# A change to a kernel

A Trainium2 kernel in raw Bass. Each change is traced through the code before it is run; then its result is given, and at the end why.

## The inputs

From the reference program:

~~~python
D_MODEL = 1024
BATCH = 1
SEQ = 512
DEPTH = 2
DEC_BATCH = 8
DEC_SEQ = 4
PAST_LEN = 2048
PAGE_SIZE = 128
N_MIXERS = 2
N_ATTN_LAYERS = (DEPTH + 1) // 2
N_CONV_LAYERS = DEPTH // 2
HEAD_DIM = 64
N_HEADS = D_MODEL // HEAD_DIM
N_KV_HEADS = 4
GQA_GROUP = N_HEADS // N_KV_HEADS
WINDOW = 128
BLOCK = WINDOW
WIN_BUF = min(WINDOW, PAST_LEN)
CONV_WIDTH = 31
D_CONV = D_MODEL
N_GROUPS = 4
EXPERTS_PER_GROUP = 8
N_EXPERTS = N_GROUPS * EXPERTS_PER_GROUP
TOP_K_IN_GROUP = 2
D_EXPERT = D_MODEL // 4
EPS = 1e-6
NEG_INF = -1e30
kernel_name = 'hybrid_swa_sink_conformer_hmoe_step'
_drawn_inputs = setup_inputs
def setup_inputs(seed: int = 0) -> dict:
    key = jax.random.key(seed)
    ks = jax.random.split(key, 32)
    f32 = jnp.float32
    def nrm(k, shape, scale):
        return jax.random.normal(k, shape, f32) * scale
    qkv_out = (N_HEADS + 2 * N_KV_HEADS) * HEAD_DIM
    return {
        'x_prompt': nrm(ks[0], (BATCH, SEQ, D_MODEL), 1.0),
        'x_sample': nrm(ks[1], (DEC_BATCH, DEC_SEQ, D_MODEL), 1.0),
        'cache_k': nrm(ks[2], (N_ATTN_LAYERS, DEC_BATCH, WIN_BUF, N_KV_HEADS, HEAD_DIM), 1.0),
        'cache_v': nrm(ks[3], (N_ATTN_LAYERS, DEC_BATCH, WIN_BUF, N_KV_HEADS, HEAD_DIM), 1.0),
        'state_conv': nrm(ks[4], (N_CONV_LAYERS, DEC_BATCH, CONV_WIDTH - 1, D_CONV), 1.0),
        'w_qkv': nrm(ks[5], (N_ATTN_LAYERS, D_MODEL, qkv_out), D_MODEL ** -0.5),
        'w_o': nrm(ks[6], (N_ATTN_LAYERS, N_HEADS * HEAD_DIM, D_MODEL), (N_HEADS * HEAD_DIM) ** -0.5),
        'attn_sinks': nrm(ks[7], (N_ATTN_LAYERS, N_HEADS), 0.5),
        'w_pw1': nrm(ks[8], (N_CONV_LAYERS, D_MODEL, 2 * D_CONV), D_MODEL ** -0.5),
        'b_pw1': nrm(ks[9], (N_CONV_LAYERS, 2 * D_CONV), 0.02),
        'w_dw': nrm(ks[10], (N_CONV_LAYERS, CONV_WIDTH, D_CONV), CONV_WIDTH ** -0.5),
        'b_dw': nrm(ks[11], (N_CONV_LAYERS, D_CONV), 0.02),
        'conv_ln_g': 1.0 + nrm(ks[12], (N_CONV_LAYERS, D_CONV), 0.02),
        'conv_ln_b': nrm(ks[13], (N_CONV_LAYERS, D_CONV), 0.02),
        'w_pw2': nrm(ks[14], (N_CONV_LAYERS, D_CONV, D_MODEL), D_CONV ** -0.5),
        'b_pw2': nrm(ks[15], (N_CONV_LAYERS, D_MODEL), 0.02),
        'norm_mix_g': 1.0 + nrm(ks[16], (DEPTH, D_MODEL), 0.02),
        'norm_ffn_g': 1.0 + nrm(ks[17], (DEPTH, D_MODEL), 0.02),
        'w_group_router': nrm(ks[18], (DEPTH, D_MODEL, N_GROUPS), D_MODEL ** -0.5),
        'b_group_router': nrm(ks[19], (DEPTH, N_GROUPS), 0.01),
        'w_expert_router': nrm(ks[20], (DEPTH, D_MODEL, N_EXPERTS), D_MODEL ** -0.5),
        'b_expert_router': nrm(ks[21], (DEPTH, N_EXPERTS), 0.01),
        'w_gate': nrm(ks[22], (DEPTH, N_EXPERTS, D_MODEL, D_EXPERT), D_MODEL ** -0.5),
        'w_up': nrm(ks[23], (DEPTH, N_EXPERTS, D_MODEL, D_EXPERT), D_MODEL ** -0.5),
        'w_down': nrm(ks[24], (DEPTH, N_EXPERTS, D_EXPERT, D_MODEL), D_EXPERT ** -0.5),
        'final_norm_g': 1.0 + nrm(ks[25], (D_MODEL,), 0.02),
    }
def setup_inputs(seed=0):
    import zlib
    import numpy as np
    out = dict(_drawn_inputs(seed))
    spreads = {}
    factors = {}
    for name, (base, spread) in spreads.items():
        noise = np.random.default_rng([zlib.crc32(name.encode()), seed]).standard_normal(out[name].shape)
        drawn = base * np.exp(spread * noise) if base else spread * noise
        out[name] = jnp.asarray(drawn.astype(out[name].dtype))
    for name, factor in factors.items():
        out[name] = (out[name] * factor).astype(out[name].dtype)
    return out
~~~

## The kernel

This version passes the check below. Parts that the changes do not touch are left out, as marked.

~~~python
from contextlib import ExitStack
import numpy as np
import concourse.bass as bass
from concourse import mybir
from concourse.alu_op_type import AluOpType as ALU
F32 = mybir.dt.float32
F32R = mybir.dt.float32r
I32 = mybir.dt.int32
U32 = mybir.dt.uint32
ACT = mybir.ActivationFunctionType
AX_X = mybir.AxisListType.X
ds = bass.ds
P = 128
D = 1024
KT = D // P
NP, NB, NQ = 512, 8, 4
NS = NB * NQ
T = NP + NS
TH = T // 2
NT = 5
H, HKV, DH = 16, 4, 64
G4 = H // HKV
WIN = 128
CW = 31
HIST = CW - 1
SEG = HIST + NQ
UW = HIST + NP + NB * SEG
NG, EG, NE = 4, 8, 32
NR = NG + NE
F = 256
CAP = 64
# ... lines 32 to 44 left out
END_TAPS = 10
assert ACT_TAPS % 4 == 0
def rows_of(t):
    return P if t < 4 else NS
class Steps:
# ... lines 50 to 53 left out
    def done(self, ins):
        ins.then_inc(self.sem, 1)
        self.n += 1
# ... lines 57 to 66 left out
def hybrid_step(nc, x_prompt, x_sample, cache_k, cache_v, state_conv, w_qkv, w_o, attn_sinks,
# ... lines 68 to 72 left out
    def sb(name, shape, dt=F32):
        return ctx.enter_context(nc.sbuf_tensor(name, shape, dt))
# ... lines 75 to 82 left out
    with ctx:
        ps = ctx.enter_context(nc.psum_tensor("ps", [P, 8, 512], F32))
        x_T = sb("x_T", [P, KT, T])
        at = {}
        at["h_T"] = nc.sbuf_base
        h_T = sb("h_T", [P, KT, T])
        at["ring"] = nc.sbuf_base
        ring = sb("ring", [P, 3, 6144])
        wring = sb("wring", [P, 2, KT, P])
        at["A"] = nc.sbuf_base
        areaA = sb("areaA", [P, KT * T])
        at["B"] = nc.sbuf_base
        areaB = sb("areaB", [P, KT * UW])
        at["C"] = nc.sbuf_base
        areaC = sb("areaC", [P, KT * T])
        at["S"] = nc.sbuf_base
        areaS = sb("areaS", [P, 5120])
# ... lines 100 to 106 stand in the diff
        attn_cols = sb("attn_cols", [P, 144])
        rstd_row = sb("rstd_row", [P, T])
        v_rows = sb("v_rows", [P, NT, 256])
        idx = sb("idx", [P, 12], U32)
        half_col = small[:, 150:151]
        h_rows = nc.dram_tensor("h_rows", [T, D], F32, kind="Internal").ap()
# ... lines 113 to 115 left out
        def halves(name, shape, area, first=0):
            return nc.alloc_sbuf_tensor_at(name, shape, F32R, offset=at[area] + 4 * first)
        w_halves_C = halves("w_halves_C", [P, 2, 2, KT, P], "C")
        w_halves_A = halves("w_halves_A", [P, 2, 2, KT, P], "A")
        back_operand = (halves("x_high", [P, KT, T], "h_T")[:, :, :], halves("x_low", [P, KT, T], "B", 2048)[:, :, :])
        h_flat = h_T[:, :, :].rearrange("p k t -> p (k t)")
        c_T = areaA[:, :].rearrange("p (k t) -> p k t", t=T)
        state_rows = areaA[0:4 * HIST, 0:2048].rearrange("p (i n) -> p i n", i=2)
        eps_col = small[:, 0:1]
        alibi = areaB[:, 0:H * 256].rearrange("p (h s) -> p h s", h=H)
# ... lines 126 to 130 left out
        NK = WIN + NS
# ... lines 132 to 135 left out
        half = lambda a: a.rearrange("p (c t) -> p c t", c=2)
# ... lines 137 to 146 left out
        def first_columns(sp, name, w, at):
            columns_landed[name] = [nc.alloc_semaphore(f"{name}_weights_landed{s}") for s in range(2)]
            for s in range(2):
                sp.dma_start(wring[:, s], columns(w, at[s])).then_inc(columns_landed[name][s], 16)
        gateup_landed, down_landed = {}, {}
        route_landed = {}
        b_rows = small[:, 84:84 + NR]
# ... lines 154 to 161 left out
        def attention_stage():
# ... lines 163 to 212 left out
            squared, rooted, inverted, diag_ready = sem("mix_squared"), sem("mix_rooted"), sem("mix_inverted"), sem("mix_diag_ready")
# ... lines 214 to 258 left out
            with nc.Block() as block:
                @block.sync
                def _(sp):
                    for t in range(NT):
                        src = x_prompt2[t * P:(t + 1) * P, :] if t < 4 else x_sample2
                        sp.dma_start(x_in[0:rows_of(t), t, :], src).then_inc(x_landed[t], 16)
# ... lines 265 to 292 left out
                    sp.dma_start(w_route[:, :, 0:NG], w_group_router[0].rearrange("(k p) g -> p k g", p=P)).then_inc(route_landed[0], 16)
                    sp.dma_start(w_route[:, :, NG:NR], w_expert_router[0].rearrange("(k p) g -> p k g", p=P)).then_inc(route_landed[0], 16)
                    sp.dma_start(b_rows[:, 0:NG], b_group_router[0:1, :].to_broadcast([P, NG])).then_inc(route_landed[0], 16)
                    sp.dma_start(b_rows[:, NG:NR], b_expert_router[0:1, :].to_broadcast([P, NE])).then_inc(route_landed[0], 16)
# ... lines 297 to 308 left out
                @block.gpsimd
                def _(gp):
                    c = Steps(gp, const_step)
                    c.done(gp.memset(ident[:, :], 0.0))
# ... lines 313 to 319 stand in the diff
                    c.done(gp.memset(small[0:CAP, 150:151], 0.0))
                    c.done(gp.affine_select(ident[:, :], ident[:, :], [[-1, P]], ALU.not_equal, 1.0,
                                            base=0, channel_multiplier=1))
                    c.link(gp.affine_select(before[:, :], ones[:, :], [[1, P]], ALU.is_gt, 0.0,
                                            base=0, channel_multiplier=-1))
                    gp.wait_ge(v_ready, 1)
                    a = Steps(gp, tables)
                    a.link(gp.iota(dist, [[-1, 2 * P]], base=WIN, channel_multiplier=1,
                                   allow_small_or_imprecise_dtypes=True))
                    a.link(gp.affine_select(dist, dist, [[-1, 2 * P]], ALU.is_ge, HIDE, base=WIN, channel_multiplier=1))
                    a.link(gp.affine_select(dist, dist, [[1, 2 * P]], ALU.is_gt, HIDE, base=0, channel_multiplier=-1))
                    for h in range(H):
                        a.done(gp.tensor_scalar(alibi[:, h, :], dist, -8.0 * 2.0 ** (-8.0 * (h + 1) / H), None, ALU.mult))
                    d = Steps(gp, masks)
                    d.done(gp.iota(s_dist[:, 0:WIN], [[-1, WIN]], base=WIN, channel_multiplier=0,
                                   allow_small_or_imprecise_dtypes=True))
                    d.done(gp.iota(s_dist[:, WIN:NK], [[0, NB], [-1, NQ]], base=0, channel_multiplier=0,
# ... lines 337 to 341 left out
                    d.done(gp.tensor_scalar(hidden[:, 0:WIN], s_dist[:, 0:WIN], float(WIN), HIDE, ALU.is_ge, ALU.mult))
                    d.link(gp.tensor_scalar(hidden[:, WIN:NK], s_dist[:, WIN:NK], 0.0, HIDE, ALU.is_lt, ALU.mult))
                    d.link(gp.tensor_tensor(s_dist, s_dist, hidden, ALU.add))
                    d.done(gp.tensor_copy(s_bias[:, :, 0:WIN], s_dist[:, 0:WIN].unsqueeze(1).to_broadcast([P, NB, WIN])))
                    d.link(gp.tensor_copy(s_bias[:, :, WIN:NK], s_dist[:, WIN:NK].unsqueeze(1).to_broadcast([P, NB, NS])))
                    for t in range(NQ):
                        view = s_bias[:, :, WIN:NK].rearrange("p b (c t) -> p b c t", t=NQ)[:, :, :, t]
                        d.done(gp.affine_select(view, view, [[1, NB], [-1, NB]], ALU.is_equal, HIDE,
                                                base=0, channel_multiplier=0))
# ... lines 351 to 354 left out
                def _(pe):
# ... lines 356 to 428 left out
                    def score(j, hf):
# ... lines 430 to 434 left out
                        for n in (2 * hf, 2 * hf + 1):
                            for a in range(2):
                                lo = DH * a
# ... lines 438 to 440 left out
                    def turn(j, n):
                        pe.wait_ge(normed, 4 * j + n + 1)
                        after(pe, probs_kept, 4 * j + n - 1)
                        for a in range(2):
                            for c in halves_of(n):
                                mm = pe.transpose(turned_bank(n)[:, a, c, :], probs[:, j % 2, n, a, c * P:(c + 1) * P], ident[:, :])
                        mm.then_inc(probs_turned, 1)
# ... lines 448 to 459 left out
                    def sample_scores():
                        pe.wait_ge(q_kept, 8)
                        pe.wait_ge(k_kept, 2)
                        for b in range(NB):
                            for new in range(2):
                                for g in range(HKV):
                                    lo, m = DH * (g % 2), g // 2
                                    q = s_q_new[lo:lo + DH, b].rearrange("p k t -> p (k t)")
                                    keys = k_T[lo:lo + DH, m, NP:T] if new else s_keys_T[lo:lo + DH, b, m, :]
                                    at = slice(WIN, NK) if new else slice(0, WIN)
# ... lines 470 to 566 left out
                def _(act):
                    rows = [(V_MIX, norm_mix_g), (V_FFN, norm_ffn_g), (V_BA, b_pw1.rearrange("l (a n) -> (l a) n", a=2)),
                            (V_BDW, b_dw), (V_LNG, conv_ln_g), (V_LNB, conv_ln_b), (V_BPW2, b_pw2), (V_DW, w_dw[0])]
                    for at, src in rows:
                        act.dma_start(vals[at:at + src.shape[0], :], src).then_inc(vals_landed, 16)
                    def take(t):
                        r, b = rows_of(t), 2 * (t % 3)
                        act.wait_ge(x_turned, t + 1)
                        nc.scalar.activation(x_T[:, :, t * P:t * P + r],
                                             ps[:, b:b + 2, :].rearrange("p b (k t) -> p (b k) t", t=P)[:, :, 0:r],
                                             ACT.Copy).then_inc(x_kept, 1)
                    def x_highs(t):
                        r = rows_of(t)
                        act.wait_ge(x_gain_done, t + 1)
                        nc.scalar.activation(x_high[:, :, t * P:t * P + r], x_gained[:, t % 2, :, 0:r], ACT.Copy).then_inc(x_high_done, 1)
                    def high(i):
# ... lines 583 to 585 left out
                        nc.scalar.activation(w[:, s, 0], wring[:, s], ACT.Copy).then_inc(w_high[s], 1)
# ... lines 587 to 595 left out
                    nc.scalar.activation(v_halves[:, 0], w_v, ACT.Copy).then_inc(v_high, 1)
# ... lines 597 to 604 left out
                    nc.scalar.activation(rstd_row[:, 0:NP], ps[:, 6, :], ACT.Copy).then_inc(rstd_kept, 1)
                    nc.scalar.activation(rstd_row[:, NP:T], ps[:, 7, 0:NS], ACT.Copy).then_inc(rstd_kept, 1)
# ... lines 607 to 615 left out
                    for r in range(4):
                        act.wait_ge(keys_turned, r + 1)
                        nc.scalar.activation(s_keys_T[:, 2 * r:2 * r + 2].rearrange("p b m s -> p (b m s)"), ps[:, 6 + r % 2, :],
                                             ACT.Copy).then_inc(keys_kept, 1)
# ... lines 620 to 632 left out
                    def keep(j, n):
# ... lines 634 to 637 left out
                        nc.scalar.activation(p_T[:, i % 3, :, c:2, :], turned_bank(n)[:, :, c:2, :], ACT.Copy).then_inc(probs_kept, 1)
                    def keep_out_high(j):
                        act.wait_ge(mixed, 4 * j + 4)
                        nc.scalar.activation(o_high[:, j, 0:NP], ps[:, 6, :], ACT.Copy).then_inc(o_high_done, 1)
# ... lines 642 to 667 left out
                    nc.scalar.activation(s_p_T.rearrange("p b r -> p (b r)"), ps[:, 2:4, :].rearrange("p c n -> p (c n)"),
                                         ACT.Copy).then_inc(s_kept, 1)
                    act.wait_ge(s_o_kept, HKV)
                    nc.scalar.activation(o_high[:, :, NP:T], s_o, ACT.Copy).then_inc(s_o_high, 1)
                    for n in range(KT):
# ... lines 673 to 677 left out
                        nc.scalar.activation(sq[:, n % 2, :], x_T[:, n, :], ACT.Square).then_inc(x_squared, 1)
                @block.vector
                def _(v):
# ... lines 681 to 683 left out
                    def gain(t):
# ... lines 685 to 687 left out
                        v.tensor_tensor(x_gained[:, t % 2, :, 0:r], x_T[:, :, t * P:t * P + r],
                                        chan[:, :, V_MIX:V_MIX + 1].to_broadcast([P, KT, r]), ALU.mult).then_inc(x_gain_done, 1)
                    def x_lows(t):
                        r = rows_of(t)
                        v.wait_ge(x_high_done, t + 1)
                        at = slice(t * P, t * P + r)
# ... lines 694 to 710 left out
                    v.reciprocal(rstd_cols, rstd_cols).then_inc(inverted, 1)
                    v.wait_ge(inverted, 1)
# ... lines 713 to 723 left out
                    def keep_q(j):
# ... lines 725 to 727 left out
                        v.tensor_tensor(half(q_T[:, j % 2, :]), ps[:, 0:2, 0:TH], half(rstd_row[:, :]), ALU.mult).then_inc(norm_step, 1)
                        v.wait_ge(norm_step, j + 1)
                        v.tensor_copy(s_q_new[:, :, j, :], q_T[:, j % 2, NP:T].rearrange("p (b t) -> p b t", b=NB)).then_inc(q_kept, 1)
# ... lines 731 to 810 left out
                    for a in range(2):
                        v.tensor_tensor(o_twice[:, :, a, :], ps[:, 7, :].rearrange("p (b d) -> p b d", d=DH),
                                        s_inv.unsqueeze(2).to_broadcast([P, NB, DH]), ALU.mult).then_inc(s_normed, 1)
                    v.wait_ge(s_o_turned, 1)
                    spread_out = ps[:, 2:4, :].rearrange("p c (b r) -> p (c b) r", r=P)
                    for g in range(HKV):
                        lo, m = DH * (g % 2), g // 2
# ... lines 818 to 821 left out
                    v.tensor_tensor(o_low[:, :, NP:T], s_o, o_high[:, :, NP:T].bitcast(F32), ALU.subtract).then_inc(s_o_ready, 1)
# ... lines 823 to 832 left out
        std, rstd = areaS[:, 0:T], areaS[:, T:2 * T]
        def norm_stage(name, prefetch=None):
            sq = areaS[:, 2 * T:4 * T].rearrange("p (b t) -> p b t", b=2)
            squared, used, rooted = sem(name + "_squared"), sem(name + "_used"), sem(name + "_rooted")
            with nc.Block() as block:
# ... lines 838 to 842 left out
                def _(act):
                    for k in range(KT):
                        if k >= 2:
                            act.wait_ge(used, k - 1)
                        nc.scalar.activation(sq[:, k % 2, :], x_T[:, k, :], ACT.Square).then_inc(squared, 1)
# ... lines 848 to 870 left out
        class Columns:
# ... lines 872 to 878 left out
            def high(self, act, s, n):
                act.wait_ge(self.landed[s], self.step * n + self.step)
                after(act, self.projected[s], n)
                nc.scalar.activation(self.w[:, s, 0], wring[:, s], ACT.Copy).then_inc(self.high_ready[s], 1)
# ... lines 883 to 885 left out
            def x_high(self, source, k):
                nc.scalar.activation(self.x[0][:, k, :], source[:, k, :], ACT.Copy).then_inc(self.x_high_ready, 1)
# ... lines 888 to 911 left out
        def project_back_stage(name, w, w_halves, operand, norm, offset, l, rows_stored, stores):
# ... lines 913 to 918 left out
            inverted, scaled, out = sem(f"{name}_inverted"), sem(f"{name}_scaled"), sem(f"{name}_operand_ready")
            route_landed[l], route_scaled[l] = sem(f"route_weights_landed{l}"), sem(f"route_weights_scaled{l}")
            with nc.Block() as block:
                @block.sync
                def _(sp):
                    sp.dma_start(w_route[:, :, 0:NG], w_group_router[l].rearrange("(k p) g -> p k g", p=P)).then_inc(route_landed[l], 16)
                    sp.dma_start(w_route[:, :, NG:NR], w_expert_router[l].rearrange("(k p) g -> p k g", p=P)).then_inc(route_landed[l], 16)
                    sp.dma_start(b_rows[:, 0:NG], b_group_router[l:l + 1, :].to_broadcast([P, NG])).then_inc(route_landed[l], 16)
                    sp.dma_start(b_rows[:, NG:NR], b_expert_router[l:l + 1, :].to_broadcast([P, NE])).then_inc(route_landed[l], 16)
# ... lines 928 to 940 left out
                def _(pe):
# ... lines 942 to 949 left out
                    def turn(n):
                        for s in range(2):
                            pe.wait_ge(added[s], n)
                            cols.multiply(pe, s, n)
                            sums(2 * n + s - 2, s, isinstance(n, int) and n == 1 and s == 0, False)
# ... lines 955 to 960 left out
                def _(v):
                    if norm:
                        v.reciprocal(ln_std, ln_std).then_inc(inverted, 1)
                    if norm:
                        v.wait_ge(inverted, 1)
# ... lines 966 to 1008 left out
        def conv_stage():
# ... lines 1010 to 1017 left out
            inverted, scaled = sem("mix1_inverted"), sem("mix1_scaled")
# ... lines 1019 to 1035 left out
            with nc.Block() as block:
# ... lines 1037 to 1046 left out
                def _(pe):
# ... lines 1048 to 1061 left out
                    def taps(k, b, early, final=False):
# ... lines 1063 to 1070 left out
                        if final:
                            pe.wait_ge(end_diag_ready, END_TAPS)
                            for j in range(END_TAPS):
                                at = CW - END_TAPS + j
# ... lines 1075 to 1103 left out
                def _(act):
# ... lines 1105 to 1135 left out
                    for j in range(END_TAPS):
                        at = V_DW + CW - END_TAPS + j
                        nc.scalar.activation(end_diag[:, j, :], ident[:, :], ACT.Copy, scale=chan[:, 7, at:at + 1]).then_inc(end_diag_ready, 1)
                    multiply(7, False)
                @block.vector
                def _(v):
                    v.reciprocal(rstd, std).then_inc(inverted, 1)
                    v.wait_ge(inverted, 1)
# ... lines 1144 to 1231 left out
        def layernorm_stage():
# ... lines 1233 to 1242 left out
            with nc.Block() as block:
                @block.tensor
                def _(pe):
# ... lines 1246 to 1251 left out
                    for k in range(KT):
                        pe.wait_ge(squared, k + 1)
                        for c in range(2):
                            mm = pe.matmul(ps[:, 2 + c, 0:TH], ones[:, :], sq[:, k % 2, c * TH:(c + 1) * TH],
# ... lines 1256 to 1258 left out
                def _(v):
                    v.tensor_copy(fresh_T.rearrange("p k (b t) -> p k b t", b=NB), u_seg[:, :, :, HIST:SEG]).then_inc(fresh_ready, 1)
                    for k in range(KT):
                        v.scalar_tensor_tensor(half(c_T[:, k, :]), ps[:, 0:2, 0:TH], -1.0 / D, half(c_T[:, k, :]),
# ... lines 1263 to 1274 left out
                def _(act):
# ... lines 1276 to 1281 left out
                    nc.scalar.activation(half(ln_std), ps[:, 2:4, 0:TH], ACT.Sqrt, scale=1.0 / D, bias=eps_col).then_inc(rooted, 1)
                    act.wait_ge(rooted, 1)
        area_route = areaS[:, :]
        off = [0]
        def part(n):
            off[0] += n
            return area_route[:, off[0] - n:off[0]]
# ... lines 1289 to 1297 stand in the diff
        g_exp, g_hot, g_rev = part(NT * NG).rearrange("p (t g) -> p t g", t=NT), part(NT * NG).rearrange("p (t g) -> p t g", t=NT), part(NE)
        counts, over, fullest_hot, most, spill, fullest = part(NE), part(2 * NE), part(NE), part(1), part(1), part(1)
        spill_int, fullest_int = part(1).bitcast(I32), part(1).bitcast(I32)
        assert off[0] <= 5120, off[0]
        final_gain, final_gain_landed = areaC[:, 3 * D:4 * D], nc.alloc_semaphore("final_gain_landed")
        rows_in = areaC[:, 0:RING * HALF].rearrange("p (s n) -> p s n", s=RING)
        rows_T = areaB[:, 0:2048].rearrange("p (s j r) -> p s j r", s=RING, j=4)
        rows_out = areaB[:, 2048:4096].rearrange("p (s n) -> p s n", s=RING)
        gateup = areaB[:, 4096:5120].rearrange("p (s f) -> p s f", s=RING)
        gated = areaB[:, 5120:5632].rearrange("p (s k r) -> p s k r", s=RING, k=2)
# ... lines 1308 to 1315 stand in the diff
            steps.link(v.scalar_tensor_tensor(pairs, number, -1.0, fars, ALU.add, ALU.add))
            steps.link(v.tensor_scalar(fars, pairs, float(T), -float(T), ALU.is_ge, ALU.mult))
            steps.link(v.tensor_tensor(toks, pairs, fars, ALU.add))
            steps.link(v.tensor_scalar(toks, toks, 2.0, half_col, ALU.mult, ALU.add))
            steps.link(v.tensor_scalar(pairs, pairs, 2.0, half_col, ALU.mult, ALU.add))
        TABLE_STEPS = 6
        table = lambda bank: ps[:, bank, 256:256 + NE]
        def make_table(v, steps, match_ready, table_made, n):
# ... lines 1324 to 1333 stand in the diff
            rstd = small[:, 124:124 + NT]
# ... lines 1335 to 1341 stand in the diff
            dif_ready, choice_ready, ranked = sem(f"route_dif_ready{l}"), sem(f"choice_ready{l}"), sem(f"ranked{l}")
# ... lines 1343 to 1350 stand in the diff
                def _(sp):
                    load_gateup(sp, l, 3, 3)
                    load_down(sp, l, 3, 3)
                    for t in range(NT):
                        r = rows_of(t)
# ... lines 1356 to 1359 left out
                @block.gpsimd
                def _(gp):
                    gp.iota(pair_no, [[T, 2], [P, NT]], base=1, channel_multiplier=1,
                            allow_small_or_imprecise_dtypes=True).then_inc(filled, 1)
# ... lines 1364 to 1378 stand in the diff
                        r = rows_of(t)
                        mm = pe.matmul(std_cols[0:r, t:t + 1], std[0:1, t * P:t * P + r], ones[0:1, 0:1], start=True, stop=True)
# ... lines 1381 to 1411 stand in the diff
                    def keep(t):
                        r, b = rows_of(t), h_banks[t % 3]
                        act.wait_ge(turned, t + 1)
                        if t >= 3:
                            act.wait_ge(h_stored[t % 3], 16)
                        by_part = ps[0:r, b:b + 2, :].rearrange("p c n -> p (c n)").rearrange("t (p k) -> t k p", k=KT)
# ... lines 1418 to 1424 stand in the diff
                    act.wait_ge(dif_ready, 1)
                    nc.scalar.activation(g_exp, g_exp, ACT.Exp).then_inc(exped, 1)
                    nc.scalar.activation(tie, tie, ACT.Exp).then_inc(exped, 1)
                    keep(4)
                @block.vector
                def _(v):
                    s = Steps(v, step)
                    wide = lambda a, n: a.unsqueeze(2).to_broadcast([P, NT, n])
                    rev = lambda n: g_rev[:, NE - n:NE].unsqueeze(1).to_broadcast([P, NT, n])
                    for k in range(KT):
                        v.tensor_scalar(h_T[:, k, :], x_T[:, k, :], chan[:, k, V_FFN + l:V_FFN + l + 1], None,
                                        ALU.mult).then_inc(gained, 1)
                    v.wait_ge(std_turned, 1)
                    v.reciprocal(rstd[:, 0:4], std_cols[:, 0:4]).then_inc(inverted, 1)
# ... lines 1439 to 1448 stand in the diff
                    s.link(v.tensor_reduce(g_top, group, AX_X, ALU.max))
                    s.link(v.tensor_tensor(g_hot, group, wide(g_top, NG), ALU.is_equal))
                    s.link(v.tensor_tensor(g_hot, g_hot, rev(NG), ALU.mult))
                    s.link(v.tensor_reduce(tie, g_hot, AX_X, ALU.max))
                    s.link(v.tensor_tensor(g_hot, g_hot, wide(tie, NG), ALU.is_equal))
                    s.link(v.tensor_tensor(g_exp, group, wide(g_top, NG), ALU.subtract))
                    by_group = lambda a: a.rearrange("p t (g e) -> p (t g) e", g=NG)
                    g_flat = g_hot.rearrange("p t g -> p (t g)").unsqueeze(2).to_broadcast([P, NT * NG, EG])
                    s.link(v.tensor_scalar(by_group(hot), g_flat, -1.0, -LOW, ALU.add, ALU.mult))
                    s.link(v.tensor_copy(taken, expert))
                    s.link(v.tensor_tensor(by_group(taken), by_group(taken), g_flat, ALU.mult))
                    s.link(v.tensor_tensor(taken, taken, hot, ALU.add))
                    for c, top in enumerate((e_top, e_next)):
                        s.link(v.tensor_reduce(top, taken, AX_X, ALU.max))
                        s.link(v.tensor_tensor(hot, taken, wide(top, NE), ALU.is_equal))
                        s.link(v.tensor_tensor(hot, hot, rev(NE), ALU.mult))
                        s.link(v.tensor_reduce(tie, hot, AX_X, ALU.max))
                        s.link(v.tensor_tensor(picked[c], hot, wide(tie, NE), ALU.is_equal))
                        if c == 0:
                            s.link(v.scalar_tensor_tensor(taken, picked[0], LOW, taken, ALU.mult, ALU.add))
                    for c in range(2):
                        s.done(v.memset(picked[c][32:64, 4, :], 0.0))
                        s.done(v.memset(picked[c][64:P, 4, :], 0.0))
                    s.wait()
                    v.tensor_tensor(taken, picked[0], picked[1], ALU.add).then_inc(choice_ready, 1)
                    v.tensor_tensor(tie, e_next, e_top, ALU.subtract).then_inc(dif_ready, 1)
                    for c in range(2):
                        s.link(v.tensor_tensor(tagged[c], picked[c], wide(pair_no[:, c * NT:(c + 1) * NT], NE), ALU.mult))
# ... lines 1477 to 1483 left out
                    ranks = rank_cols.rearrange("p (t e) -> p t e", t=NT)
                    for c in range(2):
                        s.link(v.tensor_tensor(hot, picked[c], ranks, ALU.mult))
# ... lines 1487 to 1495 left out
        def expert_stage(l):
# ... lines 1497 to 1504 left out
            next_step, next_match, next_table = sem(f"next_step{l}"), sem(f"next_match_ready{l}"), sem(f"next_table_made{l}")
# ... lines 1506 to 1549 left out
            def fill_idx(gp, s, e, sem_, of, at):
                gp.tensor_copy(idx[:, at + s:at + s + 1], of[:, ds(e, 1)]).then_inc(sem_, 1)
# ... lines 1552 to 1559 left out
            with nc.Block() as block:
                @block.sync
                def _(sp):
                    if l == 1:
                        sp.dma_start(final_gain, final_norm_g.rearrange("(a n) -> a n", a=1).to_broadcast([P, D])).then_inc(final_gain_landed, 16)
# ... lines 1565 to 1579 left out
                def _(gp):
# ... lines 1581 to 1597 left out
                    turns = (NE - AHEAD - RING) // RING
# ... lines 1599 to 1611 left out
                def _(pe):
                    def turn(x):
                        pe.wait_ge(gathered[x.s], 16 * x.q + 16)
                        after(pe, turned_kept, x.e - 1)
                        turn_rows(pe, x.s, x.odd).then_inc(turned, 1)
# ... lines 1617 to 1625 left out
                    def step(x, first, final):
                        if not final:
                            turn(x.shift(1))
                        if not first:
                            hidden(x.shift(-1))
                        pe.wait_ge(turned_kept, x.e + 1)
                        pe.wait_ge(gateup_landed[l][x.s], 32 * x.q + 32)
# ... lines 1633 to 1640 stand in the diff
                    everywhere(pe, step)
                    hidden(Nth(0, last))
                    out(Nth(0, last))
                @block.scalar
# ... lines 1645 to 1665 left out
                def _(v):
# ... lines 1667 to 1678 left out
                    def next_rows():
# ... lines 1680 to 1692 left out
                        v.wait_ge(next_table, 1)
# ... lines 1694 to 1703 left out
        def overflow_stage(l, turn_rows, gate_and_up, turn_hidden, down, keep_turned, keep_gateup, silu_gate, times_up, keep_out,
                           fill_idx, gather, scatter):
            names = ("idle match_ready table_made table_ready table_step landed idx_ready gathered turned turned_kept gateup_done "
                     "gateup_kept hid_turned silued hid_kept down_done out_kept scattered").split()
            o = {n: sem(f"more_{n}{l}") for n in names}
            with nc.Block() as block:
                def over(eng, body, before_round=None, before=None):
                    spilled = eng.value_load(spill_int[0:1, 0:1], min_val=0, max_val=2 * NE)
                    with eng.If(spilled > 1):
                        if before:
                            before()
                        with eng.Fori(0, CHUNKS - 1) as j:
                            if before_round:
                                before_round(j)
                            with eng.Fori(0, NE) as e:
                                body(e, NE * j + e, j)
# ... lines 1720 to 1727 left out
                def _(gp):
# ... lines 1729 to 1736 left out
                        gp.wait_ge(o["scattered"], 16 * n + 16)
                        gp.sem_inc(o["idle"], 1)
                    over(gp, body, before=lambda: gp.sem_inc(o["idle"], 1))
# ... lines 1740 to 1747 stand in the diff
                        pe.wait_ge(o["turned_kept"], n + 1)
                        pe.wait_ge(o["landed"], 48 * n + 48)
                        gate_and_up(pe, 0, 0).then_inc(o["gateup_done"], 1)
# ... lines 1751 to 1767 left out
                def _(v):
                    def table_of(j):
                        v.wait_ge(o["idle"], NE * j + 1)
                        s = Steps(v, o["table_step"], (TABLE_STEPS + 1) * j)
                        s.link(v.tensor_scalar(rank, rank, -float(CAP), None, ALU.add))
                        make_table(v, s, o["match_ready"], o["table_made"], j)
# ... lines 1774 to 1780 left out
        def combine_stage(l):
# ... lines 1782 to 1787 left out
            ssq, rstd = small[:, 140:145], small[:, 145:150]
# ... lines 1789 to 1841 left out
            def to_outputs():
                diag_ready, turned, summed = sem("weights_diag_ready"), sem("x_rows_turned"), sem("final_summed")
                squared, rooted, inverted = sem("final_squared"), sem("final_rooted"), sem("final_inverted")
                y_ready, y_stored = sem("y_ready"), sem("y_stored")
                with nc.Block() as block:
# ... lines 1847 to 1882 left out
                    def _(v):
# ... lines 1884 to 1888 left out
                        def finish(t):
                            r = rows_of(t)
                            v.wait_ge(rooted, t + 1)
                            v.reciprocal(rstd[0:r, t:t + 1], rstd[0:r, t:t + 1]).then_inc(inverted, 1)
                            v.wait_ge(inverted, t + 1)
                            v.scalar_tensor_tensor(pairs[0:r, t, 1, :], x_rows[0:r, t, :], rstd[0:r, t:t + 1], final_gain[0:r, :],
                                                   ALU.mult, ALU.mult).then_inc(y_ready, 1)
                        for t in range(NT):
                            v.tensor_scalar(diag[:, t, :], ident[:, :], weight[:, t:t + 1], None, ALU.mult).then_inc(diag_ready, 1)
# ... lines 1898 to 1945 left out
~~~

## The check

Each version is built for the chip and then run in the instruction-level simulator with its race detector on. The run must end, and the outputs must be finite and agree with the reference within bounds. A version can fail by a data race, a semaphore race, a deadlock, NaN or inf, wrong values, a read of memory that it has not written, or a refusal by the build. The simulator fills memory that was never written with NaN and refuses most reads of bytes that still belong to an earlier tile. The race detector takes semaphore waits and drains, with what follows from them, as order. Queue order serves between TensorE's matmuls and transposes, except in the row-tile case below; on another engine it does not order a compute instruction's write after an earlier compute instruction's read, whatever the distance. It also counts as data races, when nothing orders them, two engines on one PSUM bank and 32-partition quadrant, reads included; two matmuls from different row tiles of one tiling mode into one bank and quadrant; and two Pool instructions in which different Q7 cores both read or both write the same 16 partitions, the cores being counted from each operand's start partition. A wait on an engine's compute instruction covers its earlier compute instructions. Most reads of SBUF or PSUM bytes last written under another tensor's name are refused, padding included.

## Change 1, to the kernel above

~~~diff
--- before.py
+++ after.py
@@ -100,7 +100,7 @@
         ident = sb("ident", [P, P])
         ones = sb("ones", [P, P])
         before = sb("before", [P, P])
-        slot_no = sb("slot_no", [P, P])
+        slot_no = sb("slot_no", [P, CAP])
         chan = sb("chan", [P, KT, NV])
         w_route = sb("w_route", [P, KT, NG + NE])
         small = sb("small", [P, 160])
@@ -313,7 +313,7 @@
                     c.done(gp.memset(ones[:, :], 1.0))
                     c.done(gp.memset(eps_col, EPS))
                     c.done(gp.memset(ssq, 1.0))
-                    c.done(gp.iota(slot_no[:, :].rearrange("p (a s) -> p a s", a=2), [[0, 2], [1, CAP]], base=0, channel_multiplier=0,
+                    c.done(gp.iota(slot_no[:, :], [[1, CAP]], base=0, channel_multiplier=0,
                                    allow_small_or_imprecise_dtypes=True))
                     c.done(gp.memset(half_col, 1.0))
                     c.wait()
@@ -1289,9 +1289,10 @@
         logits = part(NT * (NG + NE)).rearrange("p (t e) -> p t e", t=NT)
         picked = [part(NT * NE).rearrange("p (t e) -> p t e", t=NT) for _ in range(2)]
         tagged = [part(NT * NE).rearrange("p (t e) -> p t e", t=NT) for _ in range(2)]
-        taken = part(NT * NE).rearrange("p (t e) -> p t e", t=NT)
+        taken_and_none = part((NT + 1) * NE).rearrange("p (t e) -> p t e", e=NE)
+        taken = taken_and_none[:, 0:NT, :]
         hot = part(NT * NE).rearrange("p (t e) -> p t e", t=NT)
-        match = part(2 * NT * P).rearrange("p (c s) -> p c s", s=P)
+        match = part(2 * NT * CAP).rearrange("p (c s) -> p c s", s=CAP)
         far, tok_of, pair_of = part(NE), part(NCH), part(NCH)
         pair_no, rank, rank_next, weight = part(2 * NT), part(2 * NT), part(2 * NT), part(2 * NT)
         g_top, g_sum, e_top, e_next, tie = part(NT), part(NT), part(NT), part(NT), part(NT)
@@ -1308,8 +1309,7 @@
         hid_T = areaB[:, 5632:6144].rearrange("p (s k r) -> p s k r", s=RING, k=2)
         def match_slots(v, ranks, match_ready):
             for c in range(2 * NT):
-                m = v.tensor_scalar(match[:, c, :], slot_no[:, :], ranks[:, c:c + 1], None, ALU.is_equal)
-            m.then_inc(match_ready, 1)
+                v.tensor_scalar(match[:, c, :], slot_no[:, :], ranks[:, c:c + 1], None, ALU.is_equal).then_inc(match_ready, 1)
         def half_row_numbers(v, steps, number, n, at):
             fars, pairs, toks = far[:, 0:n], pair_of[:, at:at + n], tok_of[:, at:at + n]
             steps.link(v.tensor_scalar(fars, number, 0.0, FAR, ALU.is_equal, ALU.mult))
@@ -1324,10 +1324,12 @@
             match_slots(v, rank, match_ready)
             v.wait_ge(table_made, n + 1)
             half_row_numbers(v, steps, table(3), NE, 0)
-        def table_matmuls(pe, table_made, bank):
+        def table_matmuls(pe, match_ready, j, table_made, bank):
             for c in range(2 * NT):
-                mm = pe.matmul(table(bank), match[:, c, :], tagged[c // NT][:, c % NT, :],
-                               start=(c == 0), stop=(c == 2 * NT - 1))
+                pe.wait_ge(match_ready, 2 * NT * j + c + 1)
+                for a in range(2):
+                    mm = pe.matmul(table(bank)[a * CAP:(a + 1) * CAP, :], match[:, c, :], tagged[c // NT][:, c % NT, :],
+                                   start=(c == 0), stop=(c == 2 * NT - 1))
             mm.then_inc(table_made, 1)
         def route_stage(l):
             std = areaB[:, 0:T]
@@ -1335,7 +1337,7 @@
             std_turned, inverted, gained = sem(f"std_turned{l}"), sem(f"rstd_ready{l}"), sem(f"x_gained{l}")
             h_scaled = sem(f"h_rows_scaled{l}")
             h_out = areaB[:, 2048:2048 + 3 * D].rearrange("p (b n) -> p b n", b=3)
-            logits_T = areaB[0:NR, 5120:5120 + T]
+            logits_T = areaB[:, 5120:5120 + T - 256]
             rooted, logits_T_done, logits_T_kept = sem(f"rooted{l}"), sem(f"logits_T_done{l}"), sem(f"logits_T_kept{l}")
             logits_done, turned = sem(f"logits_done{l}"), sem(f"x_turned{l}")
             filled, step, exped = sem(f"route_filled{l}"), sem(f"route_step{l}"), sem(f"route_exped{l}")
@@ -1343,8 +1345,8 @@
             match_ready, table_made = sem(f"match_ready{l}"), sem(f"table_made{l}")
             h_stored = [sem(f"h_rows_stored{l}{b}") for b in range(3)]
             h_banks = (4, 6, 0)
-            std_cols = ps[:, 3, 300:300 + NT]
-            route_rows = ps[:, 2, 0:NT * NR].rearrange("p (t e) -> p t e", t=NT)
+            std_cols = ps[:, 1, 300:300 + NT]
+            route_rows = lambda t: ps[:, 2, t * NR:(t + 1) * NR] if t < 2 else ps[:, 3, 320 + (t - 2) * NR:320 + (t - 1) * NR]
             rank_cols, count_cols = ps[:, 3, 0:NT * NE], ps[:, 3, NT * NE:(NT + 1) * NE]
             with nc.Block() as block:
                 @block.sync
@@ -1364,15 +1366,16 @@
                     gp.iota(g_rev, [[-1, NE]], base=NE, channel_multiplier=0,
                             allow_small_or_imprecise_dtypes=True).then_inc(filled, 1)
                     gp.memset(logits, 0.0).then_inc(filled, 1)
+                    gp.memset(taken_and_none[:, NT, :], 0.0).then_inc(filled, 1)
                     gp.memset(rows_in, 0.0).then_inc(filled, 1)
-                    gp.wait_ge(filled, 4)
+                    gp.wait_ge(filled, 5)
                 @block.tensor
                 def _(pe):
                     pe.wait_ge(route_scaled[l], 1)
                     for k in range(KT):
                         for c in range(2):
-                            mm = pe.matmul(ps[0:NR, c, 0:TH], w_route[:, k, :], x_T[:, k, c * TH:(c + 1) * TH],
-                                           start=(k == 0), stop=(k == KT - 1))
+                            mm = pe.matmul(ps[64 * c:64 * c + NR, 0, 0:(256, T - 256)[c]], w_route[:, k, :],
+                                           x_T[:, k, (0, 256)[c]:(256, T)[c]], start=(k == 0), stop=(k == KT - 1))
                     mm.then_inc(logits_T_done, 1)
                     pe.wait_ge(rooted, 1)
                     for t in range(NT):
@@ -1381,31 +1384,29 @@
                     mm.then_inc(std_turned, 1)
                     def turn(t):
                         r, b = rows_of(t), h_banks[t % 3]
+                        if t == 2:
+                            pe.wait_ge(inverted, 2)
                         if t >= 3:
                             pe.wait_ge(h_scaled, t - 2)
                         for k in range(KT):
                             mm = pe.transpose(ps[0:r, b + k // 4, (k % 4) * P:(k % 4 + 1) * P],
                                               h_T[:, k, t * P:t * P + r], ident[:, :])
                         mm.then_inc(turned, 1)
+                    pe.wait_ge(logits_T_kept, 2)
+                    for t in range(NT):
+                        r, lo, at = rows_of(t), 64 * (t // 2 > 0), (t - 2 * (t // 2 > 0)) * P
+                        mm = pe.transpose(route_rows(t)[0:r, :], logits_T[lo:lo + NR, at:at + r], ident[lo:lo + NR, lo:lo + NR])
+                    mm.then_inc(logits_done, 1)
                     pe.wait_ge(gained, KT)
-                    turn(0)
-                    pe.wait_ge(logits_T_kept, 1)
                     for t in range(NT):
-                        r = rows_of(t)
-                        mm = pe.transpose(route_rows[0:r, t, :], logits_T[:, t * P:t * P + r], ident[0:NR, 0:NR])
-                    mm.then_inc(logits_done, 1)
-                    for t in range(1, NT):
                         turn(t)
                     pe.wait_ge(choice_ready, 1)
-                    for t in range(NT):
-                        out = rank_cols[:, t * NE:(t + 1) * NE]
-                        for u in range(t + 1):
-                            pe.matmul(out, (before if u == t else ones)[:, :], taken[:, u, :], start=(u == 0), stop=(u == t))
+                    pe.matmul(ps[:, 3, 0:(NT + 1) * NE], before[:, :], taken_and_none.rearrange("p t e -> p (t e)"), start=True, stop=False)
                     for u in range(NT):
-                        mm = pe.matmul(count_cols, ones[:, :], taken[:, u, :], start=(u == 0), stop=(u == NT - 1))
+                        mm = pe.matmul(ps[:, 3, (u + 1) * NE:(NT + 1) * NE].rearrange("p (t e) -> p t e", e=NE), ones[:, :],
+                                       taken[:, u:u + 1, :].to_broadcast([P, NT - u, NE]), start=False, stop=(u == NT - 1))
                     mm.then_inc(ranked, 1)
-                    pe.wait_ge(match_ready, 1)
-                    table_matmuls(pe, table_made, 3)
+                    table_matmuls(pe, match_ready, 0, table_made, 3)
                 @block.scalar
                 def _(act):
                     nc.scalar.activation(half(std), ps[:, 6:8, 0:TH], ACT.Sqrt, scale=1.0 / D, bias=eps_col).then_inc(rooted, 1)
@@ -1418,7 +1419,8 @@
                         nc.scalar.activation(h_out[0:r, t % 3, :].rearrange("t (k p) -> t k p", k=KT), by_part,
                                              ACT.Copy, scale=rstd[0:r, t:t + 1]).then_inc(h_scaled, 1)
                     act.wait_ge(logits_T_done, 1)
-                    nc.scalar.activation(half(logits_T), ps[0:NR, 0:2, 0:TH], ACT.Copy).then_inc(logits_T_kept, 1)
+                    nc.scalar.activation(logits_T[0:NR, 0:256], ps[0:NR, 0, 0:256], ACT.Copy).then_inc(logits_T_kept, 1)
+                    nc.scalar.activation(logits_T[64:64 + NR, :], ps[64:64 + NR, 0, 0:T - 256], ACT.Copy).then_inc(logits_T_kept, 1)
                     act.wait_ge(inverted, 2)
                     for t in range(4):
                         keep(t)
@@ -1439,10 +1441,10 @@
                     v.reciprocal(rstd[0:NS, 4:5], std_cols[0:NS, 4:5]).then_inc(inverted, 1)
                     v.wait_ge(inverted, 2)
                     v.wait_ge(logits_done, 1)
-                    v.wait_ge(filled, 3)
+                    v.wait_ge(filled, 4)
                     for t in range(NT):
                         r = rows_of(t)
-                        s.done(v.scalar_tensor_tensor(logits[0:r, t, :], route_rows[0:r, t, :], rstd[0:r, t:t + 1], b_rows[0:r, :],
+                        s.done(v.scalar_tensor_tensor(logits[0:r, t, :], route_rows(t)[0:r, :], rstd[0:r, t:t + 1], b_rows[0:r, :],
                                                       ALU.mult, ALU.add))
                     s.wait()
                     group, expert = logits[:, :, 0:NG], logits[:, :, NG:NG + NE]
@@ -1633,8 +1635,7 @@
                         after(pe, gateup_kept, x.e - 1)
                         gate_and_up(pe, x.s, x.odd).then_inc(gateup_done, 1)
                         if first:
-                            pe.wait_ge(next_match, 1)
-                            table_matmuls(pe, next_table, 7)
+                            table_matmuls(pe, next_match, 0, next_table, 7)
                         else:
                             out(x.shift(-1))
                     turn(Nth(0, 0))
@@ -1740,8 +1741,7 @@
                 @block.tensor
                 def _(pe):
                     def table_of(j):
-                        pe.wait_ge(o["match_ready"], j + 1)
-                        table_matmuls(pe, o["table_made"], 3)
+                        table_matmuls(pe, o["match_ready"], j, o["table_made"], 3)
                     def body(e, n, j):
                         pe.wait_ge(o["gathered"], 16 * n + 16)
                         turn_rows(pe, 0, 0).then_inc(o["turned"], 1)
~~~

### Trace

1. Hunks in order.
 - `slot_no` becomes [P, 64], and its iota becomes one dimension.
 - `taken_and_none` has 6×32 columns, with `taken` its first five blocks; `match` becomes 10×64.
 - `match_slots` increments once per slice, ten times per call.
 - `table_matmuls` waits per slice and issues two 64-column matmuls to partitions 0:64 and 64:128.
 - `logits_T` becomes areaB columns 5120:5408, on two partition groups.
 - `std_cols` moves from bank 3 to bank 1; `route_rows(t)` is in bank 2 for t<2 and bank 3 columns 320:428 for t≥2.
 - Pool gains a memset and `filled` reaches 5. Logits matmuls go to bank 0 only.
 - `turn(2)` waits for `inverted`; the route transposes move ahead of `turn(0)`.
 - Rank sums become six matmuls. ACT copies `logits_T` twice. DVE waits `filled` 4.
 - The two other table callers pass `next_match, 0` and `o["match_ready"], j`.

2. areaS. `taken` grows by 32 columns and `match` shrinks by 640, so `off[0]` falls and the assert holds. `slot_no` saves 256 bytes per partition. The iota fills all 64 columns, the same 0..63 each half held before. Constants still take one `c.done`.

3. Zero block. Pool increments `filled` for two iotas, `logits`, the zero block and `rows_in`: 1..5. DVE waits 4, which the zero block completes; DVE later raises `choice_ready`, and PE waits for it before reading block 5. All Pool operands start at partition 0, so each core stays on its own partitions. DVE never writes block 5, since `taken` stops at NT.

4. Logits. For c=0, `w_route[:, k, :]` (M=36) against x_T columns 0:256 goes to ps[0:36, 0, 0:256]. For c=1, columns 256:544 go to ps[64:100, 0, 0:288]. Do two open groups in bank 0 clear each other? The Trainium skill's PSUM page limits a first matmul's clearing to the bank times the quadrants written. M=36 covers quadrants 0–1, and from 64 quadrants 2–3, so they are disjoint. Both are K=128 matmuls, one row tile, and their column tiles start at 0 and 64. Different column tiles may share a bank.

5. ACT copies. Both wait `logits_T_done`. The first writes rows 0:36, columns 0:256; the second rows 64:100, columns 0:288. PE waits `logits_T_kept` 2 before reading. Transpose windows: t=0 lo 0 at 0; t=1 lo 0 at 128; t=2 lo 64 at 0 (token 256); t=3 at 128; t=4 at 256 with r=32, ending at 288. All these bytes were written by ACT under areaB's name. The region ends at 5408 of 6512 columns and starts where `h_out` ends (2048+3072=5120). `ident[64:100, 64:100]` is a true 36×36 identity on the same partitions as the data.

6. Row tiles. Transposes t=0,1 contract partitions 0:36; t=2..4 contract 64:100. These are two row tiles of one mode, and queue order does not serve between them on one bank. Do they meet? `route_rows` sends t<2 to bank 2 columns 0:72, t≥2 to bank 3 columns 320:428. No shared bank. The std matmuls (K=1, row tile 0) write bank 1, not bank 3, so they do not meet t=2 either. Later bank 3 writers are K=128 and follow `choice_ready`.

7. Bank 1. `turn(2)` has b=0 and writes banks 0 and 1. DVE's reciprocals read `std_cols` there; PE waits `inverted` 2 first. Bank 0's ACT readers are closed by `logits_T_kept` 2. While PE writes std in bank 1, ACT reads only bank 0. ACT's `keep(2)` reads banks 0–1 after `turned` 3, hence after the reciprocals. DVE reads banks 2 and 3 during the turns, which use banks 4–7, 0 and 1. `turn(1)` on banks 6–7 follows `rooted`, which closes the Sqrt read.

8. Cycle question: can the new waits lock? PE: logits, `rooted`, std, `logits_T_kept`, transposes, `gained`, turns 0 and 1, `inverted`. DVE: eight gains, `std_turned`, reciprocals, `logits_done`. The reciprocals need only `std_turned`, which PE gives before any of these new waits. ACT gives `rooted` and both copies before its own wait on `inverted`. `turn(3)` wants `h_scaled` 1 from `keep(0)`, which needs `turned` 1. `keep(3)` needs `turned` 4; ACT then waits `dif_ready`, which DVE gives without the turns. PE's `turn(4)` wants `h_scaled` 2. No cycle.

9. Rank sums. The first matmul, start=True over 192 columns, puts before-products in blocks 0..4 and zero in block 5, setting all bits. u=0 adds ones·taken_0 to blocks 1..5 (160 columns), u=2 adds taken_2 to 3..5, u=4 adds to block 5 only. Block t therefore gets its own before term plus all u<t; block 5 gets all five counts. Shapes: output [P, 5−u, 32], moving operand [P, 5−u, 32] with a zero step on a size-1 dimension. A moving source may repeat, and N is at most 192. The only stop is on u=4, over block 5: are blocks 0..4 left unreadable? On the chip no: the PSUM page measures the last-matmul flag as without effect there, and `ranked` sits on that last matmul.

10. Tables. For c=0 both halves have start=True, clearing quadrants 0–1 and 2–3 separately; each half then accumulates c=1..9. Partitions 0:64 and 64:128 receive equal sums, as the duplicated 128 columns gave. Operands are K=128, M=64, N=32, in one bank through two column tiles. Ranks in bank 3 columns 0:192 keep their data. The increment is on the final matmul, and matmuls complete in order.

11. Earlier start: PE now begins after match 0 rather than match 9. Could DVE be reading bank 3 then? From match 0 to its `table_made` wait, DVE runs only further matches, reading `slot_no` and `rank` in SBUF. Its PSUM reads and `tagged` writes precede match 0, and a wait covers earlier work. Each slice c is read only after count c+1. In overflow, j=0 waits 1..10 and j=1 waits 11..20, matching ten increments per round; `match` is rewritten only after DVE waits `table_made`. The body of `next_rows` is partly left out; its printed `v.wait_ge(next_table, 1)` agrees with one increment. Whether `10*j + c + 1` strains registers is not shown; `48 * n + 48` is lowered alike.

12. Weighing. The riskiest new access is the `logits_T` transposes from partitions 64:100, a second row tile; the `route_rows` bank split closes it. Next is `turn(2)` over `std_cols`, closed by `pe.wait_ge(inverted, 2)`. No fault was found; residual risk is in the left-out callers and in builder rules on the broadcast moving operand. The forecast is a pass.

Verdict before the run: it passes the check (chance of passing: 84 in 100).

### Result

The version passed the check. It also gave the right result on a Trainium2 chip.

## Why change 1 passed

A near version failed with a data race:

~~~text
PsumBankConflict: PSUM bank conflict (core 0): PE WRITE(ps) and the earlier PE WRITE(ps) both use PSUM bank 2, partitions 0-31, and nothing orders them: the earlier instruction is PE instruction #1522 and engine PE is only synchronized with PE instructions through #1515. PSUM collision: two Tensor Engine matmuls from different row tiles (stationary operands at SBUF partitions 0 and 64, tiling mode 64x128) write the same PSUM bank quadrant (partitions 0-127 and 0-127) without ordering. The PE array runs different row tiles of one tiling mode concurrently; on trn2 this is NRT error 1004 (PSUM_COLLISION) at 4 or more fp32 columns per matmul and silently wrong sums at 1-2 columns.
[cut]
~~~

From that version to this one (the hunks that bear on the fault; 5 others are left out):

~~~diff
--- before.py
+++ after.py
@@ -1345,6 +1346,6 @@
             h_stored = [sem(f"h_rows_stored{l}{b}") for b in range(3)]
             h_banks = (4, 6, 0)
-            std_cols = ps[:, 3, 300:300 + NT]
-            route_rows = ps[:, 2, 0:NT * NR].rearrange("p (t e) -> p t e", t=NT)
+            std_cols = ps[:, 1, 300:300 + NT]
+            route_rows = lambda t: ps[:, 2, t * NR:(t + 1) * NR] if t < 2 else ps[:, 3, 320 + (t - 2) * NR:320 + (t - 1) * NR]
             rank_cols, count_cols = ps[:, 3, 0:NT * NE], ps[:, 3, NT * NE:(NT + 1) * NE]
             with nc.Block() as block:
@@ -1392,5 +1396,5 @@
                     for t in range(NT):
                         r, lo, at = rows_of(t), 64 * (t // 2 > 0), (t - 2 * (t // 2 > 0)) * P
-                        mm = pe.transpose(route_rows[0:r, t, :], logits_T[lo:lo + NR, at:at + r], ident[lo:lo + NR, lo:lo + NR])
+                        mm = pe.transpose(route_rows(t)[0:r, :], logits_T[lo:lo + NR, at:at + r], ident[lo:lo + NR, lo:lo + NR])
                     mm.then_inc(logits_done, 1)
                     pe.wait_ge(gained, KT)
~~~

The place most open to breaking was the set of route transposes. `logits_T` now lies on two partition groups, so `lo` is 0 for t=0,1 and 64 for t=2..4: the stationary operands start at SBUF partitions 0 and 64, which are different row tiles. The TensorE queue does not order two such writes to one bank and quadrant; the tiling guide quoted on the Trainium skill's PSUM page leaves that to software.

The line that keeps it right is `route_rows = lambda t: ps[:, 2, t * NR:(t + 1) * NR] if t < 2 else ps[:, 3, ...]`. Row tile 0 writes bank 2 and row tile 64 writes bank 3. Moving `std_cols` to bank 1 also keeps DVE's reciprocals, which read it, out of bank 3, where the t≥2 transposes write.

The near version put all five outputs in `ps[:, 2, 0:NT * NR]`. Its message names bank 2, partitions 0 and 64 and tiling mode 64x128, which fits a pair such as the t=1 and t=2 transposes (likely; the message gives only the earlier id, #1522). Before this change all five transposes read `logits_T` from partition 0, so there was one row tile.

The trace in hindsight. The forecast was right. Step 6 decided it: two row tiles, "No shared bank". Step 7 closed the cost of moving `std_cols`, since `turn(2)` writes bank 1 only after `pe.wait_ge(inverted, 2)`. Recounts hold: 1280 − 640 = 640 columns gone from `match`, 5120 + 288 = 5408, 320 + 3·36 = 428, 6·32 = 192, ten increments per table. Step 11 rested partly on the left-out body of `next_rows` and left the lowering of `10*j + c + 1` open; the pass settles the first for the build and the run, and the second for the build. It also settles the builder's acceptance of the broadcast moving operand, which step 12 left open.

To carry over. When a change moves matmul or transpose operands to a second start partition, list the row tile, the tiling mode and the output bank and quadrant of each, and check that different row tiles of one tiling mode share no bank and quadrant unless a wait or a drain orders them.
